# A change to a kernel

A Trainium2 kernel in Tile. Each change is traced through the code before it is run; then its result is given, and at the end why.

## The inputs

From the reference program:

~~~python
D_MODEL = 1024
BATCH = 1
SEQ = 256
DEPTH = 2
NORM_EPS = 1e-6
MASK_VALUE = -1e30
D_FF = 2816
N_BRANCHES = 4
BRANCH_WIDTH = 512
HG_HEADS = 4
HG_KDIM = 128
HG_VDIM = BRANCH_WIDTH // HG_HEADS
HG_CHUNK = 64
S5_GROUP = 16
S5_GROUPS = BRANCH_WIDTH // S5_GROUP
S5_STATE = 64
S5_DT_MIN = 1e-3
S5_DT_MAX = 1e-1
CONV_CH = BRANCH_WIDTH
CONV_WIDTH = 31
ATT_HEAD_DIM = 128
ATT_CONFIGS = ((128, 1), (512, 4), (2048, 16))
ATT_GROUPS = len(ATT_CONFIGS)
ATT_HEADS_PER_GROUP = BRANCH_WIDTH // ATT_HEAD_DIM
ATT_HEADS = ATT_GROUPS * ATT_HEADS_PER_GROUP
ATT_QBLOCK = 128
ROPE_THETA = 500000.0
ROPE_DIM = ATT_HEAD_DIM // 4
IN_SPLITS = (HG_HEADS * HG_KDIM, HG_HEADS * HG_KDIM, HG_HEADS * HG_VDIM, HG_HEADS * HG_VDIM,
             BRANCH_WIDTH, 2 * CONV_CH, 3 * ATT_HEADS * ATT_HEAD_DIM, N_BRANCHES * D_MODEL)
IN_WIDTH = int(sum(IN_SPLITS))
IN_SPLIT_POINTS = tuple(int(v) for v in np.cumsum(IN_SPLITS)[:-1])
kernel_name = 'hybrid_gated_parallel_mixers'
~~~

The reference program's inputs, by name, type and shape:

~~~text
x: float32 [1, 256, 1024]
positions: int32 [1, 256]
ffn1_norm: float32 [2, 1024]
ffn1_w_gate: float32 [2, 1024, 2816]
ffn1_w_up: float32 [2, 1024, 2816]
ffn1_w_down: float32 [2, 2816, 1024]
mix_norm: float32 [2, 1024]
w_in: float32 [2, 1024, 12288]
hg_lb_logits: float32 [2, 512]
hg_gnorm: float32 [2, 512]
s5_a_re: float32 [2, 32, 64]
s5_a_im: float32 [2, 32, 64]
s5_log_dt: float32 [2, 32]
s5_b_re: float32 [2, 32, 64, 16]
s5_b_im: float32 [2, 32, 64, 16]
s5_c_re: float32 [2, 32, 16, 64]
s5_c_im: float32 [2, 32, 16, 64]
s5_d: float32 [2, 512]
s5_w_glu: float32 [2, 512, 1024]
conv_w: float32 [2, 31, 512]
conv_b: float32 [2, 512]
conv_ln_g: float32 [2, 512]
conv_ln_b: float32 [2, 512]
w_branch: float32 [2, 4, 512, 1024]
w_out: float32 [2, 1024, 1024]
ffn2_norm: float32 [2, 1024]
ffn2_w_gate: float32 [2, 1024, 2816]
ffn2_w_up: float32 [2, 1024, 2816]
ffn2_w_down: float32 [2, 2816, 1024]
final_norm: float32 [1024]
~~~

## The kernel

This version passes the check below. Parts that the changes do not touch are left out, as marked.

~~~python
import math
from collections import deque
from contextlib import ExitStack
import numpy as np
import concourse.bass as bass
import concourse.tile as tile
from concourse import mybir
from concourse._compat import with_exitstack
from concourse.masks import make_identity
F32 = mybir.dt.float32
FR = mybir.dt.float32r
I32 = mybir.dt.int32
AF = mybir.ActivationFunctionType
ALU = mybir.AluOpType
AX = mybir.AxisListType
P = 128
DM = 1024
DFF = 2816
DEPTH = 2
EPS = 1e-6
NEG = -1e30
SC = 128.0 ** -0.5
W_COLS = 12288
C_Q, C_F, C_I, C_G, C_U, C_CA, C_CB, C_ATT, C_GATE = 0, 512, 1024, 1536, 2048, 2560, 3072, 3584, 8192
NW = 5
NRAW = 4
NHEAP = 23
LAG = 2.4
GO = -1
EARLY = 0.0
NHALF = 10
TWO_PI = 2.0 * math.pi
CW1 = 6.28125
CW2 = float(np.float32(TWO_PI - CW1) - np.float32(np.fmod(np.float32(TWO_PI - CW1), 2.0 ** -20)))
CW3 = TWO_PI - CW1 - CW2
MAGIC = 12582912.0
class Paced:
    def __init__(self, engine, cost):
        self.engine, self.cost, self.at = engine, cost, 0.0
    def __getattr__(self, name):
        f = getattr(self.engine, name)
        if name == "dma_start":
            return f
        def call(*args, **kw):
            self.at += self.cost(name, args)
            return f(*args, **kw)
        return call
def size(ap):
    return math.prod(ap.shape[1:])
def dve_cost(name, args):
    n = size(args[0])
    if name == "tensor_copy" or name == "tensor_scalar" and n > 64:
        return 0.08 + n / 1600
    return 0.1 + n / 960
def act_cost(name, args):
    return 0.1 + size(args[0]) / 1150
def pe_cost(name, args):
    if name == "transpose":
        return 0.11
    n = size(args[2])
    return max(0.107, n / 2370 * (1 if args[2].dtype == FR else 4))
class Stream:
    def __init__(self, nc, pool, groups, act, dve):
        self.nc, self.pool, self.act, self.dve = nc, pool, act, dve
        self.loads, self.slots = [], []
        for loads, slots in groups:
            base = len(self.loads)
            self.loads += loads
            self.slots += [(base + i, view) for i, view in slots]
        self.left = [0] * len(self.loads)
        for i, _ in self.slots:
            self.left[i] += 1
        self.raw = {}
        self.n_load = self.n_high = self.n_split = self.n_taken = self.n_done = 0
        self.ready = deque()
    def load(self):
        while self.n_load < len(self.loads) and len(self.raw) < NRAW:
            parts, k = self.loads[self.n_load]
            raw = self.pool.tile([P, 2048], F32, tag="raw", name=f"raw{self.n_load}", bufs=NRAW)
            raw = raw.rearrange("p (k f) -> p k f", k=k)
            for src, c0, n in parts:
                self.nc.sync.dma_start(raw[:, :, c0:c0 + n], src)
            self.raw[self.n_load] = raw
            self.n_load += 1
    def high(self):
        if self.n_high >= len(self.slots) or self.n_high - self.n_done > NW or self.n_high > self.n_split:
            return
        i, view = self.slots[self.n_high]
        src = view(self.raw[i])
        hi = self.pool.tile([P, 1024], FR, tag="whi", name=f"whi{self.n_high}", bufs=NW + 1)
        hv = hi.rearrange("p (k f) -> p k f", k=src.shape[1])
        self.act.activation(hv, src, AF.Copy)
        self.half = (i, src, hv)
        self.n_high += 1
    def pump(self, n=1):
        for _ in range(n):
            self.load()
            if self.n_high == self.n_split:
                self.high()
            if self.n_high == self.n_split or self.n_split - self.n_done >= NW:
                return
            i, src, hv = self.half
            lo = self.pool.tile([P, 1024], FR, tag="wlo", name=f"wlo{self.n_split}", bufs=NW)
            lv = lo.rearrange("p (k f) -> p k f", k=src.shape[1])
            self.dve.tensor_tensor(lv, src, hv.bitcast(F32), op=ALU.subtract)
            self.ready.append((hv, lv))
            self.n_split += 1
            self.left[i] -= 1
            if not self.left[i]:
                del self.raw[i]
            self.load()
            self.high()
    def take(self):
        while not self.ready:
            before = self.n_split
            self.pump()
            assert self.n_split > before
        self.n_taken += 1
        return self.ready.popleft()
    def done(self, n=1):
        self.n_done += n
        assert self.n_done <= self.n_taken
@with_exitstack
def trunk(ctx, tc, x_in, positions, ffn1_norm, ffn1_w_gate, ffn1_w_up, ffn1_w_down, mix_norm, w_in,
          hg_lb_logits, hg_gnorm, s5_a_re, s5_a_im, s5_log_dt, s5_b_re, s5_b_im, s5_c_re, s5_c_im,
          s5_d, s5_w_glu, conv_w, conv_b, conv_ln_g, conv_ln_b, w_branch, w_out, ffn2_norm,
          ffn2_w_gate, ffn2_w_up, ffn2_w_down, final_norm, out, dbg=None):
    nc = tc.nc
    V, S, T, G = Paced(nc.vector, dve_cost), Paced(nc.scalar, act_cost), Paced(nc.tensor, pe_cost), nc.gpsimd
    ctx.enter_context(tc.manual_schedule())
    sb = ctx.enter_context(tc.tile_pool(name="sb", bufs=1))
    ps = ctx.enter_context(tc.tile_pool(name="ps", bufs=1, space=bass.MemoryType.PSUM))
    dr = ctx.enter_context(tc.tile_pool(name="dr", bufs=1, space=bass.MemoryType.DRAM))
    def const(shape, name, dtype=F32):
        return sb.tile(shape, dtype, tag=name, name=name, bufs=1)
    def H(shape, name, dtype=F32):
        return sb.tile(shape, dtype, tag="heap", name=name, bufs=NHEAP)
    def H2(shape, name, dtype=F32):
        return sb.tile(shape, dtype, tag="half", name=name, bufs=NHALF)
    U8 = mybir.dt.uint8
    def acc_bank(name):
        return ps.tile([P, 512], F32, tag="acc", name=name, bufs=4)
    def tr_bank(name):
        return ps.tile([P, 512], F32, tag="mx", name=name, bufs=4)
    def mx_bank(name):
        return ps.tile([P, 512], F32, tag="mx", name=name, bufs=4)
    def tiny(shape, name, bufs=4):
        return sb.tile(shape, F32, tag=name, name=name, bufs=bufs)
    def split(hi, lo, src, eng_hi=None):
        S.activation(hi, src, AF.Copy)
        V.tensor_tensor(lo, src, hi.bitcast(F32), op=ALU.subtract)
    groups = []
    def rows_of(w, r0, n, c0, w_):
        return w[r0:r0 + n, c0:c0 + w_].rearrange("(k p) f -> p k f", p=P)
    def g_tok(w, pieces):
        loads = []
        for i in range(2):
            parts, at = [], 0
            for c0, n in pieces:
                parts.append((rows_of(w, 512 * i, 512, c0, n), at, n))
                at += n
            loads.append((parts, 4))
        groups.append((loads, [(i, lambda r, j=j: r[:, 2 * j:2 * j + 2, :]) for i in range(2) for j in range(2)]))
    def g_feat(w, c0, n=512):
        if n == 512:
            loads = [([(rows_of(w, 512 * i, 512, c0, 512), 0, 512)], 4) for i in range(2)]
            groups.append((loads, [(i, lambda r, j=j: r[:, :, 256 * j:256 * j + 256])
                                   for j in range(2) for i in range(2)]))
        else:
            loads = [([(rows_of(w, 0, 1024, c0, 256), 0, 256)], 8)]
            groups.append((loads, [(0, lambda r, j=j: r[:, 4 * j:4 * j + 4, :]) for j in range(2)]))
    def g_rows_feat(w, order):
        for h in range(2):
# ... lines 174 to 176 left out
            i = 0
            while i < 4:
                j = i + 1
                while j < 4 and cols[j] == cols[j - 1] + 1:
                    j += 1
                parts.append((rows_of(w, 0, 512, P * cols[i], P * (j - i)), P * i, P * (j - i)))
                i = j
            groups.append(([(parts, 4)], [(0, lambda r, j=j: r[:, :, 256 * j:256 * j + 256]) for j in range(2)]))
    def g_rows(w):
        for i in range(w.shape[0] // 256):
            groups.append(([([(rows_of(w, 256 * i, 256, 0, 1024), 0, 1024)], 2)],
                           [(0, lambda r, j=j: r[:, j:j + 1, :]) for j in range(2)]))
    FFC = [(i * 512, 512) for i in range(5)] + [(2560, 256)]
    def g_ffn(wg, wu, wd):
        for c0, n in FFC:
            for w in (wg, wu):
                if c0 == 0:
                    g_tok(w, [(0, 512)])
                else:
                    g_feat(w, c0, n)
        g_rows(wd)
    GLU_ORDER = [(i, 4 + i) for i in range(4)]
    BR_ORDER = [(2 * i, 2 * i + 1) for i in range(4)]
    PIECES = [(k, h, g) for h in range(4) for k in range(3) for g in range(3)]
    def att_runs(i):
        return [(C_ATT + 1536 * k + 512 * g + P * h, P) for k, h, g in PIECES[4 * i:4 * i + 4]]
    ORDER = [("i",), ("u",), ("f",), ("q",), ("g",)] + [("att", i) for i in range(9)] + [("b",), ("a",)] + \
        [("gate", 0), ("branch", 0), ("gate", 1), ("glu",), ("branch", 1), ("gate", 3), ("branch", 3),
         ("gate", 2), ("branch", 2)]
    SIMPLE = {"i": C_I, "u": C_U, "b": C_CB, "a": C_CA, "q": C_Q, "f": C_F, "g": C_G}
    for l in range(DEPTH):
        g_ffn(ffn1_w_gate[l], ffn1_w_up[l], ffn1_w_down[l])
        for what, *arg in ORDER:
            if what in "ig":
                g_tok(w_in[l], [(SIMPLE[what], 512)])
            elif what in SIMPLE:
                g_feat(w_in[l], SIMPLE[what])
            elif what == "att":
                g_tok(w_in[l], att_runs(arg[0]))
            elif what == "gate":
                for half in range(2):
                    g_feat(w_in[l], C_GATE + 1024 * arg[0] + 512 * half)
            elif what == "glu":
                g_rows_feat(s5_w_glu[l], GLU_ORDER)
            else:
                g_rows_feat(w_branch[l, arg[0]], BR_ORDER)
        for half in range(2):
            g_tok(w_out[l], [(512 * half, 512)])
        g_ffn(ffn2_w_gate[l], ffn2_w_up[l], ffn2_w_down[l])
    ws = Stream(nc, sb, groups, S, V)
    side = []
    def start(gen, late=0):
        job = [late, gen, False, 0]
        side.append(job)
        side.sort(key=lambda j: j[0])
        return job
    def step(job):
        at = [e.at for e in (V, S)]
        try:
            ticks = next(job[1]) or 0
        except StopIteration:
            side.remove(job)
            return False
        job[2] = ticks == GO
        if not job[2]:
            job[3] = max([e.at + 0.25 for e, a in zip((V, S), at) if e.at > a] + [T.at + 2.6 * ticks]) - EARLY
        return True
    def room():
        return V.at - T.at < LAG and S.at - T.at < LAG
    def finish(job):
        while job in side:
            for j in list(side):
                step(j)
    free = [3]
    def grab(n=1):
        while free[0] < n:
            yield
        free[0] -= n
    def drop(n=1):
        free[0] += n
    def tick(quiet=False):
        ws.pump()
        V.at, S.at = max(V.at, T.at), max(S.at, T.at)
        for job in list(side):
            if quiet or not room():
                return
            if job[2] or job[3] <= T.at:
                while step(job) and job[2] and room():
                    pass
    ident = const([P, P], "ident")
    make_identity(nc, ident)
    x = [const([P, DM], f"x{t}") for t in range(2)]
    for t in range(2):
        nc.scalar.dma_start(x[t], x_in[0, t * P:(t + 1) * P, :])
    gain_src = []
    for l in range(DEPTH):
        gain_src += [ffn1_norm[l], mix_norm[l], ffn2_norm[l]]
    gain_src.append(final_norm)
    gains = {}
    def load_gain(n):
        if n < len(gain_src) and n not in gains:
            g = H([P, DM], f"gain{n}")
            src = gain_src[n]
            nc.scalar.dma_start(g, bass.AP(tensor=src.tensor, offset=src.offset, ap=[[0, P], [1, DM]]))
            gains[n] = g
    load_gain(0)
    ws.load()
    neghalf = const([P, 1], "neghalf")
    G.memset(neghalf, -0.5)
    halfpi = const([P, 1], "halfpi")
    G.memset(halfpi, math.pi / 2)
    NV = 32
    rows = H2([P, P], "rows")
    r0 = 0
    col = {}
    for key, src in (("lb", hg_lb_logits), ("cb", conv_b), ("lg", conv_ln_g), ("lbn", conv_ln_b)):
        nc.scalar.dma_start(rows[r0:r0 + 8, :], src.rearrange("l (b p) -> (l b) p", p=P))
        col[key] = r0
        r0 += 8
    rows5 = H2([96, P], "rows5")
    nc.scalar.dma_start(rows5[0:32, :], s5_a_re.rearrange("l (j g) p -> (l j) (g p)", g=2))
    nc.scalar.dma_start(rows5[32:64, :], s5_a_im.rearrange("l (j g) p -> (l j) (g p)", g=2))
    ldt2 = const([96, 2], "ldt2")
    nc.scalar.dma_start(ldt2[64:96, :], s5_log_dt.rearrange("l (j g) -> (l j) g", g=2))
    rowsw = [H2([124, P], f"rowsw{l}") for l in range(DEPTH)]
    for l in range(DEPTH):
        nc.scalar.dma_start(rowsw[l], conv_w[l].rearrange("w (b p) -> (w b) p", p=P))
    posr = H2([2, P], "posr", I32)
    nc.scalar.dma_start(posr, positions.rearrange("o (b p) -> (o b) p", p=P))
    vcol = const([P, NV], "vcol")
    cw = [const([P, 31, 4], f"cw{l}") for l in range(DEPTH)]
    s5p = const([P, 96], "s5p")
    lbc = const([P, 4], "lbc")
    omlb = const([P, 4], "omlb")
    omlbs = const([P, 4], "omlbs")
    cosd = const([P, 2, 32], "cosd")
    sind = const([P, 2, 32], "sind")
    amask = const([P, 3, 256], "amask")
    hmask = const([P, 7, 64], "hmask", mybir.dt.uint8)
    def range_reduce(dst, src, tag):
        k = H2(list(src.shape), "rr_k" + tag)
        V.tensor_scalar(k, src, 1.0 / TWO_PI, None, op0=ALU.mult)
        V.tensor_scalar(k, k, MAGIC, None, op0=ALU.add)
        V.tensor_scalar(k, k, MAGIC, None, op0=ALU.subtract)
        V.scalar_tensor_tensor(dst, k, -CW1, src, op0=ALU.mult, op1=ALU.add)
        V.scalar_tensor_tensor(dst, k, -CW2, dst, op0=ALU.mult, op1=ALU.add)
        V.scalar_tensor_tensor(dst, k, -CW3, dst, op0=ALU.mult, op1=ALU.add)
        V.tensor_scalar(dst, dst, math.pi, -math.pi, op0=ALU.min, op1=ALU.max)
    s5v = {}
    def prepare():
        dd = H([P, 3, 256], "dd", I32)
        di = H([P, 3, 256], "di", I32)
        lev = H2([P, 4, P], "lev", I32)
        G.iota(dd[:, 0, :], pattern=[[-1, 256]], base=P, channel_multiplier=1)
        yield
        V.tensor_scalar(di[:, 1, :], dd[:, 0, :], 3, None, op0=ALU.bitwise_and)
        V.tensor_scalar(di[:, 2, :], dd[:, 0, :], 15, None, op0=ALU.bitwise_and)
        neg = H2([P, 256], "neg")
        V.tensor_scalar(neg, dd[:, 0, :], 0.0, NEG, op0=ALU.is_lt, op1=ALU.mult)
        for g in range(3):
            if g == 0:
                V.tensor_scalar(amask[:, g, :], dd[:, 0, :], 128.0, NEG, op0=ALU.is_gt, op1=ALU.mult)
            else:
                V.tensor_scalar(amask[:, g, :], di[:, g, :], 0.0, NEG, op0=ALU.not_equal, op1=ALU.mult)
            V.tensor_tensor(amask[:, g, :], amask[:, g, :], neg, op=ALU.min)
# ... lines 342 to 351 left out
        b = mx_bank("prep0")
        T.transpose(b[:, :NV], rows[:NV, :], ident[:NV, :NV])
        V.tensor_copy(vcol, b[:, :NV])
        yield
        for l in range(DEPTH):
            b = mx_bank(f"prepw{l}")
            T.transpose(b[:, :124], rowsw[l], ident[:124, :124])
            V.tensor_copy(cw[l].rearrange("p w b -> p (w b)"), b[:, :124])
            yield
        V.tensor_copy(rows5[64:96, :].rearrange("r (g p) -> r g p", g=2),
                      ldt2[64:96, :, None].to_broadcast([32, 2, 64]))
        yield
        b = mx_bank("prep5")
        T.transpose(b[:, :96], rows5, ident[:96, :96])
        V.tensor_copy(s5p, b[:, :96])
        posf = H2([2, P], "posf")
        V.tensor_copy(posf, posr)
        yield
        b = mx_bank("preppos")
        T.transpose(b[:, :2], posf, ident[:2, :2])
        pcol = tiny([P, 2], "pcol", 1)
        V.tensor_copy(pcol, b[:, :2])
        inv = np.float32(500000.0) ** (-np.arange(16, dtype=np.float32) / np.float32(16))
# ... lines 375 to 381 left out
        red = H2([P, 2, 16], "red")
        src = H2([P, 2, 16], "angc")
        V.tensor_copy(src, ang[:, :, 0, :])
        range_reduce(red, src, "rope")
        yield
        S.activation(sind[:, :, 16:32], red, AF.Sin)
# ... lines 388 to 391 left out
        yield
        e = tiny([P, 4, 4], "lbe", 1)
        l0, l1 = vcol[:, col["lb"]:col["lb"] + 4], vcol[:, col["lb"] + 4:col["lb"] + 8]
        V.tensor_tensor(e[:, 0], l0, l1, op=ALU.max)
        V.tensor_tensor(e[:, 1], l0, e[:, 0], op=ALU.subtract)
# ... lines 397 to 407 left out
        def t5(name):
            if name in ("mag", "cth", "sth", "zr", "zi"):
                return const([P, 32], "s5" + name)
            return t5t[:, t5n.setdefault(name, len(t5n)), :]
        are, aim, ldt = s5p[:, 0:32], s5p[:, 32:64], s5p[:, 64:96]
        dt, xr, mag, th, thr = t5("dt"), t5("xr"), t5("mag"), t5("th"), t5("thr")
        S.activation(dt, ldt, AF.Exp)
        V.tensor_tensor(xr, are, dt, op=ALU.mult)
# ... lines 416 to 420 left out
        S.activation(hs, thr, AF.Sin, scale=0.5)
        V.scalar_tensor_tensor(ab, thr, -1.0, thr, op0=ALU.mult, op1=ALU.max)
        S.activation(hc, ab, AF.Sin, bias=halfpi, scale=-0.5)
# ... lines 424 to 429 left out
        S.activation(th2, xr, AF.Tanh, scale=0.5)
# ... lines 431 to 443 left out
        V.tensor_tensor(t1, are, are, op=ALU.mult)
# ... lines 445 to 447 left out
        V.tensor_tensor(t1, m1, are, op=ALU.mult)
# ... lines 449 to 451 left out
        V.tensor_tensor(t1, abim, are, op=ALU.mult)
# ... lines 453 to 462 left out
    def s5_tables(l):
# ... lines 464 to 530 left out
        T.transpose(b[:, 0:16], dx.rearrange("h a i c -> h (a i c)"), ident[:16, :16])
        dcol = tiny([P, 16], "dcol", 1)
        V.tensor_copy(dcol, b[:, 0:16])
        ct = H2([P, 2, 16, 16], "ct")
        for k in range(2):
            b = mx_bank(f"s5c{k}")
            for a in range(4):
                for g in range(2):
                    T.matmul(b[64 * g:64 * g + 64, a * P:(a + 1) * P], craw[:, k, a, :], ident, start=True, stop=True)
            bv = b.rearrange("p (j g c) -> p j g c", g=2, c=16)
            for g in range(2):
                S.activation(ct[64 * g:64 * g + 64, k], bv[64 * g:64 * g + 64, :, g, :], AF.Copy)
            yield
        for half in range(2):
# ... lines 545 to 548 left out
            for k in range(2):
# ... lines 550 to 552 left out
                if k == 0:
                    V.tensor_tensor(C4[0][:, hs], u1, u2, op=ALU.subtract)
                else:
                    V.scalar_tensor_tensor(C4[1][:, hs], u1, -1.0, u2, op0=ALU.mult, op1=ALU.subtract)
                yield GO
        kb = [mx_bank(f"s5k{g}") for g in range(2)]
        for quarter in range(4):
            half, h0 = quarter // 2, 4 * (quarter % 2)
            hs = slice(4 * quarter, 4 * quarter + 4)
            CA = H2([P, 2, 4, 4, 16], "CA")
            BA = H2([P, 2, 4, 4, 16], "BA")
# ... lines 564 to 577 left out
        for g in range(2):
            bv = kb[g].rearrange("p (h s c) -> p s h c", h=8, s=4)
            for i in range(4):
                for i0 in range(i + 1):
                    if i0 == 0:
                        V.tensor_scalar(K4v[:, g, i], bv[:, i], mi[:, 0:1], None, op0=ALU.mult)
                    else:
                        V.scalar_tensor_tensor(K4v[:, g, i], bv[:, i - i0], mi[:, i0:i0 + 1], K4v[:, g, i],
                                               op0=ALU.mult, op1=ALU.add)
# ... lines 587 to 593 left out
        yield GO
        e = [tiny([P, 2, 16], f"s5e{i}", 1) for i in range(2)]
        V.tensor_copy(e[0][:, 0], cth)
        V.tensor_copy(e[0][:, 1], sth)
        i = 0
        def square(i):
            c_, s_, d = e[i][:, 0], e[i][:, 1], e[1 - i]
            V.tensor_tensor(tt[:, 0], c_, c_, op=ALU.mult)
            V.tensor_tensor(tt[:, 1], s_, s_, op=ALU.mult)
            V.tensor_tensor(d[:, 0], tt[:, 0], tt[:, 1], op=ALU.subtract)
            V.scalar_tensor_tensor(d[:, 1], c_, 2.0, s_, op0=ALU.mult, op1=ALU.mult)
            return 1 - i
# ... lines 606 to 609 left out
        n = 1
        while n < 64:
            cb, sb_ = (e[i][:, k, :, None].to_broadcast([P, 16, n]) for k in range(2))
            for k, op in ((0, ALU.subtract), (1, ALU.add)):
                u1, u2 = H2([P, 16, 32], "u1"), H2([P, 16, 32], "u2")
                V.tensor_tensor(u1[:, :, :n], ctab[:, :, :n], (cb, sb_)[k], op=ALU.mult)
                V.tensor_tensor(u2[:, :, :n], stab[:, :, :n], (sb_, cb)[k], op=ALU.mult)
                V.tensor_tensor((ctab, stab)[k][:, :, n:2 * n], u1[:, :, :n], u2[:, :, :n], op=op)
                if n > 4:
                    yield GO
            n *= 2
            if n < 64:
                i = square(i)
            yield GO
    def mm3(o, ah, al, bh, bl, first, last):
        T.matmul(o, ah, bh, start=first, stop=False)
        T.matmul(o, ah, bl, start=False, stop=False)
        T.matmul(o, al, bh, start=False, stop=last)
    def cols_tok(hT, evac, name, outer=False, between=None, before_last=None):
        banks = [acc_bank(f"{name}_t{t}") for t in range(2)]
        slots = []
        def part(t, s):
            hi, lo = slots[s]
            for k in range(2):
                kk = 2 * s + k
                hh, hl = hT[0][kk // 4], hT[1][kk // 4]
                tc_ = slice(t * P, (t + 1) * P)
                mm3(banks[t], hh[:, kk % 4, tc_], hl[:, kk % 4, tc_], hi[:, k, :], lo[:, k, :], kk == 0, kk == 7)
        if outer:
            for t in range(2):
                for s in range(4):
                    if t == 0:
                        slots.append(ws.take())
                    if t == 1 and s == 3 and before_last:
                        before_last()
                    part(t, s)
                    if t == 1:
                        ws.done()
                    if s == 1:
                        tick(True)
                evac(t, banks[t])
                tick(True)
                if t == 0 and between:
                    between()
        else:
            for s in range(4):
                slots.append(ws.take())
                for t in range(2):
                    part(t, s)
                    if s == 3:
                        if t == 1:
                            ws.done()
                        evac(t, banks[t])
                if s < 3:
                    ws.done()
                tick()
    def cols_feat(hT, evac, name, n=512):
        for half in range(n // 256):
            slots = [ws.take() for _ in range(2)]
            bank = acc_bank(f"{name}_h{half}")
            for fb in range(2):
                fs = slice(fb * P, (fb + 1) * P)
                for kk in range(8):
                    hi, lo = slots[kk // 4]
                    mm3(bank[:, fb * 256:(fb + 1) * 256], hi[:, kk % 4, fs], lo[:, kk % 4, fs],
                        hT[0][kk // 4][:, kk % 4, :], hT[1][kk // 4][:, kk % 4, :], kk == 0, kk == 7)
                if fb == 0:
                    tick()
            ws.done(2)
            evac(half, bank)
            tick()
    def rows_feat(yT, evac, name, slots=(0, 1, 2, 3)):
        for i in range(4):
            bank = acc_bank(f"{name}_{i}")
            hi, lo = ws.take()
            for fb in range(2):
                fs = slice(fb * P, (fb + 1) * P)
                for k in range(4):
                    mm3(bank[:, fb * 256:(fb + 1) * 256], hi[:, k, fs], lo[:, k, fs],
                        yT[0][:, slots[k], :], yT[1][:, slots[k], :], k == 0, k == 3)
            ws.done()
            evac(i, bank)
            tick()
    norm_no = [0]
    def norm_stats(t):
        ss = tiny([P, 2], "ss")
        junk = H2([P, 512], "junk")
        for n in range(2):
            S.activation(junk, x[t][:, n * 512:(n + 1) * 512], AF.Square, scale=1.0 / 32.0, accum_out=ss[:, n:n + 1])
        var = tiny([P, 2], "var")
        V.scalar_tensor_tensor(var[:, 0:1], ss[:, 0:1], EPS, ss[:, 1:2], op0=ALU.add, op1=ALU.add)
        G.tensor_tensor(var[:, 1:2], var[:, 0:1], neghalf, op=ALU.pow)
        return var[:, 1:2]
    def norm_rows(t, rstd, n):
        xn = H([P, DM], f"xn{n}_{t}")
        for b in range(2):
            bs = slice(512 * b, 512 * b + 512)
            V.scalar_tensor_tensor(xn[:, bs], x[t][:, bs], rstd, gains[n][:, bs], op0=ALU.mult, op1=ALU.mult)
        return xn
    def norm_turn(t, xn, n, hT):
        for b in range(2):
            bank = tr_bank(f"xT{n}_{t}{b}")
            for i in range(4):
                f = 4 * b + i
                T.transpose(bank[:, i * P:(i + 1) * P], xn[:, f * P:(f + 1) * P], ident)
            bv = bank.rearrange("p (k f) -> p k f", k=4)
            split(hT[0][b][:, :, t * P:(t + 1) * P], hT[1][b][:, :, t * P:(t + 1) * P], bv)
    class Norm:
        def __init__(self, final=False):
            self.n, self.final = norm_no[0], final
            norm_no[0] += 1
            self.xn = {}
            if not final:
                self.hT = ([H([P, 4, 256], f"hTh{self.n}_{b}", FR) for b in range(2)],
                           [H([P, 4, 256], f"hTl{self.n}_{b}", FR) for b in range(2)])
        def rows(self, t):
            rstd = norm_stats(t)
            self.xn[t] = norm_rows(t, rstd, self.n)
            if self.final:
                nc.sync.dma_start(out[0, t * P:(t + 1) * P, :], self.xn[t])
            if t == 1:
                del gains[self.n]
        def turn(self, t):
            if t in self.xn and not self.final:
                norm_turn(t, self.xn.pop(t), self.n, self.hT)
    def ffn(norm, tail):
        hT = norm.hT
        gT = ([], [])
        waiting = deque()
        for c, (c0, n) in enumerate(FFC):
            gh = H([P, 4, 256], f"gh{c}", FR) if n == 512 else H2([P, 2, 256], f"gh{c}", FR)
            gl = H([P, 4, 256], f"gl{c}", FR) if n == 512 else H2([P, 2, 256], f"gl{c}", FR)
            gT[0].append(gh)
            gT[1].append(gl)
            sg = {}
            if c == 0:
                def ev_gate(t, bank):
                    sg[t] = H2([P, 512], f"sg{t}")
                    S.activation(sg[t], bank, AF.Silu)
                def ev_up(t, bank, gh=gh, gl=gl, sg=sg):
                    V.tensor_tensor(sg[t], bank, sg[t], op=ALU.mult)
                    g = sg[t]
                    def turn():
                        yield
                        b = tr_bank(f"gT{t}")
                        for i in range(4):
                            T.transpose(b[:, i * P:(i + 1) * P], g[:, i * P:(i + 1) * P], ident)
                        split(gh[:, :, t * P:(t + 1) * P], gl[:, :, t * P:(t + 1) * P],
                              b.rearrange("p (k f) -> p k f", k=4))
                    start(turn())
                cols_tok(hT, ev_gate, "gate0", outer=True, between=lambda: norm.turn(1))
                cols_tok(hT, ev_up, "up0")
            else:
                def ev_gate(h, bank):
                    sg[h] = H2([P, 512], f"sg{h}")
                    S.activation(sg[h], bank, AF.Silu)
                def ev_up(h, bank, gh=gh, gl=gl):
                    V.tensor_tensor(sg[h], bank, sg[h], op=ALU.mult)
                    split(gh[:, 2 * h:2 * h + 2, :], gl[:, 2 * h:2 * h + 2, :],
                          sg[h].rearrange("p (k f) -> p k f", k=2))
                cols_feat(hT, ev_gate, f"gate{c}", n)
                cols_feat(hT, ev_up, f"up{c}", n)
        acc = [[acc_bank(f"down{t}{n}") for n in range(2)] for t in range(2)]
        NK, TAIL = 22, 5
        late = []
        def down(t, k, slot):
            hi, lo = slot
            gh, gl = gT[0][k // 4], gT[1][k // 4]
            tc_ = slice(t * P, (t + 1) * P)
            for n in range(2):
                ns = slice(n * 512, (n + 1) * 512)
                mm3(acc[t][n], gh[:, k % 4, tc_], gl[:, k % 4, tc_], hi[:, 0, ns], lo[:, 0, ns], k == 0, k == NK - 1)
        for k in range(NK - TAIL):
            slot = ws.take()
            down(0, k, slot)
            down(1, k, slot)
            ws.done()
            tick()
        for t in range(2):
            for i, k in enumerate(range(NK - TAIL, NK)):
                if t == 0:
                    late.append(ws.take())
                elif i == TAIL - 1:
                    tail.norm.turn(0)
                down(t, k, late[i])
                if t == 1:
                    ws.done()
                    tick(True)
            tail.rows(t, acc[t], 0.5)
    class Tail:
        def __init__(self, final=False):
            self.norm, self.final = None, final
        def rows(self, t, acc, scale):
            if t == 0:
                self.norm = Norm(self.final)
                load_gain(self.norm.n)
            for i in range(2):
                V.scalar_tensor_tensor(x[t][:, i * 512:(i + 1) * 512], acc[i], scale, x[t][:, i * 512:(i + 1) * 512],
                                       op0=ALU.mult, op1=ALU.add)
            self.norm.rows(t)
    def mixers(l, norm, tail):
        hT = norm.hT
        yT = {}
        m = {}
        gnb = H2([P, 512], "gnb")
        gsrc = hg_gnorm[l]
        nc.scalar.dma_start(gnb, bass.AP(tensor=gsrc.tensor, offset=gsrc.offset, ap=[[0, P], [1, 512]]))
        def pair(name):
            return H([P, 4, 256], name + "h", FR), H([P, 4, 256], name + "l", FR)
        def hgrn():
            qT, kT, Pm = m["qT"], m["kT"], m["lf"]
            while "s5" not in m:
                yield
            K = H([P, 4, 256], "KL")
# ... lines 824 to 826 left out
            def halves(a, mm):
                return a.rearrange("p h t -> p (h t)").rearrange("p (n s m) -> p n s m", s=2, m=mm)
            ERs, ELs = {}, {}
            def decays(lev):
# ... lines 831 to 838 left out
                if lev >= 6:
                    for i in range(nb):
                        S.activation(EL[:, i, :], Pv[:, i, 0, :], AF.Exp, bias=Pv[:, i, 0, mm - 1:mm], scale=-1.0)
                elif lev > 0:
                    V.tensor_tensor(EL, tot, Pv[:, :, 0, :], op=ALU.subtract)
                    S.activation(EL, EL, AF.Exp)
                if lev < 7:
                    V.tensor_tensor(Pv[:, :, 1, :], Pv[:, :, 1, :], tot, op=ALU.add)
            def factors(lev):
                kv, qv, Kv = (halves(a, 1 << lev) for a in (kT, qT, K))
                V.tensor_tensor(ERs[lev], ERs[lev], qv[:, :, 1, :], op=ALU.mult)
                if lev > 0:
                    V.tensor_tensor(Kv[:, :, 0, :], ELs.pop(lev), kv[:, :, 0, :], op=ALU.mult)
            yield
            for half in range(2):
                yield from grab()
                b = mx_bank(f"hd{half}")
                for p4 in range(4):
                    p8 = 4 * half + p4
                    h, blk = p8 // 2, p8 % 2
                    T.matmul(b[:, p4 * P:(p4 + 1) * P], kT[:, h, blk * P:(blk + 1) * P],
                             qT[:, h, blk * P:(blk + 1) * P], start=True, stop=True)
                if half == 0:
                    decays(0)
                else:
                    factors(0)
                yield
# ... lines 866 to 868 left out
            for lev in range(8):
# ... lines 870 to 873 left out
                if lev < 7:
                    for p8 in range(8):
                        h, blk = p8 // 2, p8 % 2
                        T.matmul(b[:, p8 * 64:(p8 + 1) * 64], K[:, h, blk * P:(blk + 1) * P],
                                 ERf[:, p8 * 64:(p8 + 1) * 64], start=True, stop=True)
                    decays(lev + 1)
                else:
                    for h in range(4):
                        T.matmul(b[:, h * P:(h + 1) * P], K[:, h, 0:P], ERf[:, h * P:(h + 1) * P],
                                 start=True, stop=True)
                yield
                if lev < 7:
# ... lines 886 to 890 left out
                    factors(lev + 1)
                else:
                    ax = H2([P, 4, P], "attx")
                    S.activation(ax, b.rearrange("p (h t) -> p h t", h=4), AF.Copy)
                drop()
                yield
            while "sg" not in m:
                yield
            v, sgn = m.pop("v"), m.pop("sg")
            yT[0] = pair("yA")
            for t in range(2):
                yield from grab()
                b = mx_bank(f"ho{t}")
                for h in range(4):
                    hs = slice(h * P, (h + 1) * P)
                    T.matmul(b[:, hs], at[:, 2 * h + t, :], v[:, t, hs], start=True, stop=(t == 0))
                    if t:
                        T.matmul(b[:, hs], ax[:, h, :], v[:, 0, hs], start=False, stop=True)
# ... lines 909 to 929 left out
        def s5():
            ctab, stab, B4, C4, K4 = tab.pop(l)
            ud = dr.tile([P, 4, 256], F32, tag=f"ud{l}", name=f"ud{l}", bufs=1)
            nc.scalar.dma_start(ud, m.pop("uT"))
            yield 4
            U = H([P, 16, 64], "U")
# ... lines 936 to 959 left out
            W = [H([P, 16, 64], f"W{k}") for k in range(2)]
# ... lines 961 to 985 left out
            X = [H([P, 16, 64], "X0"), W[0]]
# ... lines 987 to 1017 left out
            zd = dr.tile([P, 16, 64], F32, tag=f"zd{l}", name=f"zd{l}", bufs=1)
# ... lines 1019 to 1078 left out
        def rope_turn(raw, pieces, name):
# ... lines 1080 to 1082 left out
            A = tiny([P, 2, 4, 32], "ropeA", 1)[:, :, :n]
            B = tiny([P, 2, 4, 32], "ropeB", 1)[:, :, :n]
# ... lines 1085 to 1126 left out
        def attend(h):
# ... lines 1128 to 1132 left out
            for qb in range(2):
# ... lines 1134 to 1170 left out
                def pv(i0, part, pT):
                    for i, (g, kb) in enumerate(part):
                        T.matmul(bo[:, 0:P], pT[:, i, :], v[:, kb, g * P:(g + 1) * P],
                                 start=(i0 + i == 0), stop=(i0 + i == len(blocks) - 1))
                for i0 in range(0, len(blocks), 3):
                    part = blocks[i0:i0 + 3]
                    b = tr_bank("pTb")
# ... lines 1178 to 1196 left out
        def ev_i(t, bank):
            if t == 0:
                m["v"] = H([P, 2, 512], "hv")
            S.activation(m["v"][:, t, :], bank, AF.Copy)
        def two(bank):
            return bank.rearrange("p (k f) -> p k f", k=2)
        def ev_u(h, bank):
            if h == 0:
                m["uT"] = H([P, 4, 256], "uT")
            S.activation(m["uT"][:, 2 * h:2 * h + 2, :].rearrange("p k (i n) -> p k n i", i=4),
                         bank.rearrange("p (k n i) -> p k n i", k=2, i=4), AF.Copy)
        def ev_q(h, bank):
            if h == 0:
                m["qT"] = H([P, 4, 256], "qT")
            S.activation(m["qT"][:, 2 * h:2 * h + 2, :], two(bank), AF.Silu)
        def ev_g(t, bank):
            if t == 0:
                m["sg"] = H([P, 2, 512], "hsg")
            S.activation(m["sg"][:, t, :], bank, AF.Silu)
            V.tensor_tensor(m["sg"][:, t, :], m["sg"][:, t, :], gnb, op=ALU.mult)
        def ev_b(h, bank):
            m["sb", h] = H2([P, 512], f"cvb{h}")
            S.activation(m["sb", h], bank, AF.Sigmoid)
        def ev_a(h, bank):
            if h == 0:
                m["z"] = H([P, 4, 256], "cz")
            V.tensor_tensor(m["z"][:, 2 * h:2 * h + 2, :], two(bank), two(m["sb", h]), op=ALU.mult)
        def ev_f(h, bank):
# ... lines 1225 to 1231 left out
            if l == 0:
                V.tensor_scalar(kT[:, hs, :], kT[:, hs, :], SC, None, op0=ALU.mult)
            else:
                for i in (2 * h, 2 * h + 1):
                    S.activation(kT[:, i, :], kT[:, i, :], AF.Copy, scale=omlbs[:, i:i + 1])
# ... lines 1237 to 1241 left out
        def attend_all(h, before):
            while before in side:
                yield
            yield from attend(h)
        merged = mT = None
        gt = None
        for what, *arg in ORDER:
            if what in "ig":
                cols_tok(hT, ev[what], "p" + what, outer=(what == "i"), between=lambda: norm.turn(1))
            elif what in SIMPLE:
                cols_feat(hT, ev[what], "p" + what)
                if what == "u":
                    gens[1] = start(s5())
                elif what == "q":
                    gens[0] = start(hgrn(), 2)
                elif what == "a":
                    gens[2] = start(conv(), 3)
            elif what == "att":
                ci = arg[0]
                cols_tok(hT, ev_att(ci), f"att{ci}")
                for h in range(4):
                    if (9 * h + 8) // 4 == ci:
                        gens[3] = start(attend_all(h, gens.get(3)), 1)
            elif what == "gate":
                gt = [H([P, 4, 256], f"gate{arg[0]}_{i}") for i in range(2)]
                for half in range(2):
                    def ev_gt(h, bank):
                        S.activation(gt[half][:, 2 * h:2 * h + 2, :], two(bank), AF.Sigmoid)
                    cols_feat(hT, ev_gt, f"pgt{arg[0]}{half}")
            elif what == "glu":
                finish(gens[1])
                yT[1] = pair("yB")
                def ev_glu(i, bank):
                    sgm, ym = H2([P, 256], "glus"), H2([P, 256], "glum")
                    S.activation(sgm, bank[:, 256:512], AF.Sigmoid)
                    V.tensor_tensor(ym.rearrange("p (n i) -> p i n", i=4), bank[:, 0:256].rearrange("p (i n) -> p i n", i=4),
                                    sgm.rearrange("p (i n) -> p i n", i=4), op=ALU.mult)
                    split(yT[1][0][:, i, :], yT[1][1][:, i, :], ym)
                rows_feat(m.pop("zT"), ev_glu, "glu", slots=(0, 2, 1, 3))
            else:
                b = arg[0]
                finish(gens[b])
                first, last = merged is None, b == 2
                if first:
                    merged = [H([P, 4, 256], f"mrg{i}") for i in range(2)]
                if last:
                    mT = ([H([P, 4, 256], f"mTh{i}", FR) for i in range(2)],
                          [H([P, 4, 256], f"mTl{i}", FR) for i in range(2)])
                def ev_br(i, bank):
                    cs = slice(2 * (i % 2), 2 * (i % 2) + 2)
                    dst, gv = merged[i // 2][:, cs, :], gt[i // 2][:, cs, :]
                    if first:
                        V.tensor_tensor(dst, two(bank), gv, op=ALU.mult)
                    else:
                        V.tensor_tensor(gv, two(bank), gv, op=ALU.mult)
                        V.tensor_tensor(dst, dst, gv, op=ALU.add)
                    if last:
                        split(mT[0][i // 2][:, cs, :], mT[1][i // 2][:, cs, :], dst)
                rows_feat(yT.pop(b), ev_br, f"br{b}")
        hold = {}
        for half in range(2):
            def ev_o(t, bank):
                hold[t, half] = bank
                if half == 1:
                    tail.rows(t, [hold[t, 0], hold[t, 1]], 1.0)
            cols_tok(mT, ev_o, f"po{half}", outer=(half == 1), before_last=lambda: tail.norm.turn(0))
    ws.pump(NW)
    norm = Norm()
    for t in range(2):
        norm.rows(t)
        if t == 0:
            norm.turn(t)
    g_prep = start(prepare())
    for l in range(DEPTH):
        def tables(l=l):
            while g_prep in side:
                yield
            yield from s5_tables(l)
        g_tab = start(tables())
        for i, phase in enumerate((ffn, mixers, ffn)):
            tail = Tail(final=(l == DEPTH - 1 and i == 2))
            if phase is mixers:
                finish(g_prep)
                finish(g_tab)
                mixers(l, norm, tail)
            else:
                ffn(norm, tail)
            norm = tail.norm
_INS = ['x', 'positions', 'ffn1_norm', 'ffn1_w_gate', 'ffn1_w_up', 'ffn1_w_down', 'mix_norm', 'w_in',
        'hg_lb_logits', 'hg_gnorm', 's5_a_re', 's5_a_im', 's5_log_dt', 's5_b_re', 's5_b_im', 's5_c_re',
        's5_c_im', 's5_d', 's5_w_glu', 'conv_w', 'conv_b', 'conv_ln_g', 'conv_ln_b', 'w_branch', 'w_out',
        'ffn2_norm', 'ffn2_w_gate', 'ffn2_w_up', 'ffn2_w_down', 'final_norm']
_OUTS = [((1, 256, 1024), 'float32')]
def kernel(**inputs):
    import numpy as _np
    import concourse.bacc as _bacc
    import concourse.tile as _tile
    from concourse import mybir as _mybir
    from concourse.bass_utils import run_bass_kernel_spmd as _run
    nc = _bacc.Bacc("TRN2", target_bir_lowering=False, num_devices=1)
    arrays, args = {}, []
    for name in _INS:
        a = _np.ascontiguousarray(inputs[name])
        arrays[f"in_{name}_dram"] = a
        args.append(nc.dram_tensor(f"in_{name}_dram", a.shape, _mybir.dt.from_np(a.dtype), kind="ExternalInput").ap())
    for i, (shape, dtype) in enumerate(_OUTS):
        dt = _mybir.dt.from_np(_np.dtype(dtype))
        args.append(nc.dram_tensor(f"out_{i}_dram", shape, dt, kind="ExternalOutput").ap())
    with _tile.TileContext(nc) as tc:
        trunk(tc, *args)
    r = _run(nc, [arrays], core_ids=[0])
    got = tuple(r.results[0][f"out_{i}_dram"] for i in range(len(_OUTS)))
    return got[0]
~~~

## The check

Each version is built for the chip and then run in the instruction-level simulator with its race detector on. The run must end, and the outputs must be finite and agree with the reference within bounds. A version can fail by a data race, a semaphore race, a deadlock, NaN or inf, wrong values, a read of memory that it has not written, or a refusal by the build. The simulator fills memory that was never written with NaN and refuses most reads of bytes that still belong to an earlier tile. Tile gives a tile its slot at its first write; tiles of one tag take their slots in the order in which the code first writes them, while other ready work may be reordered; a deadlock over slots is found when the kernel is built.

## Change 1, to the kernel above

~~~diff
--- before.py
+++ after.py
@@ -26,6 +26,7 @@
 NRAW = 4
 NHEAP = 23
 LAG = 2.4
+TAIL = 5
 GO = -1
 EARLY = 0.0
 NHALF = 10
@@ -73,8 +74,8 @@
         self.raw = {}
         self.n_load = self.n_high = self.n_split = self.n_taken = self.n_done = 0
         self.ready = deque()
-    def load(self):
-        while self.n_load < len(self.loads) and len(self.raw) < NRAW:
+    def load(self, n=NRAW):
+        while self.n_load < len(self.loads) and len(self.raw) < n:
             parts, k = self.loads[self.n_load]
             raw = self.pool.tile([P, 2048], F32, tag="raw", name=f"raw{self.n_load}", bufs=NRAW)
             raw = raw.rearrange("p (k f) -> p k f", k=k)
@@ -266,8 +267,7 @@
     ident = const([P, P], "ident")
     make_identity(nc, ident)
     x = [const([P, DM], f"x{t}") for t in range(2)]
-    for t in range(2):
-        nc.scalar.dma_start(x[t], x_in[0, t * P:(t + 1) * P, :])
+    nc.sync.dma_start(x[0], x_in[0, 0:P, :])
     gain_src = []
     for l in range(DEPTH):
         gain_src += [ffn1_norm[l], mix_norm[l], ffn2_norm[l]]
@@ -277,9 +277,11 @@
         if n < len(gain_src) and n not in gains:
             g = H([P, DM], f"gain{n}")
             src = gain_src[n]
-            nc.scalar.dma_start(g, bass.AP(tensor=src.tensor, offset=src.offset, ap=[[0, P], [1, DM]]))
+            (nc.scalar if n else nc.sync).dma_start(g, bass.AP(tensor=src.tensor, offset=src.offset, ap=[[0, P], [1, DM]]))
             gains[n] = g
     load_gain(0)
+    ws.load(1)
+    nc.sync.dma_start(x[1], x_in[0, P:2 * P, :])
     ws.load()
     neghalf = const([P, 1], "neghalf")
     G.memset(neghalf, -0.5)
@@ -289,20 +291,22 @@
     rows = H2([P, P], "rows")
     r0 = 0
     col = {}
-    for key, src in (("lb", hg_lb_logits), ("cb", conv_b), ("lg", conv_ln_g), ("lbn", conv_ln_b)):
-        nc.scalar.dma_start(rows[r0:r0 + 8, :], src.rearrange("l (b p) -> (l b) p", p=P))
+    for key in ("lb", "cb", "lg", "lbn"):
         col[key] = r0
         r0 += 8
     rows5 = H2([96, P], "rows5")
-    nc.scalar.dma_start(rows5[0:32, :], s5_a_re.rearrange("l (j g) p -> (l j) (g p)", g=2))
-    nc.scalar.dma_start(rows5[32:64, :], s5_a_im.rearrange("l (j g) p -> (l j) (g p)", g=2))
     ldt2 = const([96, 2], "ldt2")
-    nc.scalar.dma_start(ldt2[64:96, :], s5_log_dt.rearrange("l (j g) -> (l j) g", g=2))
     rowsw = [H2([124, P], f"rowsw{l}") for l in range(DEPTH)]
-    for l in range(DEPTH):
-        nc.scalar.dma_start(rowsw[l], conv_w[l].rearrange("w (b p) -> (w b) p", p=P))
     posr = H2([2, P], "posr", I32)
-    nc.scalar.dma_start(posr, positions.rearrange("o (b p) -> (o b) p", p=P))
+    def load_rows():
+        for key, src in (("lb", hg_lb_logits), ("cb", conv_b), ("lg", conv_ln_g), ("lbn", conv_ln_b)):
+            nc.scalar.dma_start(rows[col[key]:col[key] + 8, :], src.rearrange("l (b p) -> (l b) p", p=P))
+        nc.scalar.dma_start(rows5[0:32, :], s5_a_re.rearrange("l (j g) p -> (l j) (g p)", g=2))
+        nc.scalar.dma_start(rows5[32:64, :], s5_a_im.rearrange("l (j g) p -> (l j) (g p)", g=2))
+        nc.scalar.dma_start(ldt2[64:96, :], s5_log_dt.rearrange("l (j g) -> (l j) g", g=2))
+        for l in range(DEPTH):
+            nc.scalar.dma_start(rowsw[l], conv_w[l].rearrange("w (b p) -> (w b) p", p=P))
+        nc.scalar.dma_start(posr, positions.rearrange("o (b p) -> (o b) p", p=P))
     vcol = const([P, NV], "vcol")
     cw = [const([P, 31, 4], f"cw{l}") for l in range(DEPTH)]
     s5p = const([P, 96], "s5p")
@@ -645,10 +649,12 @@
                     part(t, s)
                     if t == 1:
                         ws.done()
-                    if s == 1:
+                        tick(True)
+                    elif s == 1:
                         tick(True)
                 evac(t, banks[t])
-                tick(True)
+                if t == 0:
+                    tick(True)
                 if t == 0 and between:
                     between()
         else:
@@ -770,7 +776,7 @@
                 cols_feat(hT, ev_gate, f"gate{c}", n)
                 cols_feat(hT, ev_up, f"up{c}", n)
         acc = [[acc_bank(f"down{t}{n}") for n in range(2)] for t in range(2)]
-        NK, TAIL = 22, 5
+        NK = 22
         late = []
         def down(t, k, slot):
             hi, lo = slot
@@ -1305,12 +1311,14 @@
                 if half == 1:
                     tail.rows(t, [hold[t, 0], hold[t, 1]], 1.0)
             cols_tok(mT, ev_o, f"po{half}", outer=(half == 1), before_last=lambda: tail.norm.turn(0))
-    ws.pump(NW)
+    S.activation(tiny([P, 1], "warm", 1), neghalf, AF.Silu)
     norm = Norm()
-    for t in range(2):
-        norm.rows(t)
-        if t == 0:
-            norm.turn(t)
+    norm.rows(0)
+    norm.turn(0)
+    ws.pump(2)
+    norm.rows(1)
+    ws.pump(2)
+    load_rows()
     g_prep = start(prepare())
     for l in range(DEPTH):
         def tables(l=l):
~~~

### Trace

1. The diff, in order.
 - `TAIL = 5` becomes a module constant; the local in `ffn` goes.
 - `Stream.load` gains a limit `n=NRAW` (tag `raw`, 4 slots).
 - `x[0]`, gain 0 and `x[1]` move from the scalar queue to sync, around a new `ws.load(1)`.
 - The loads of `rows`, `rows5`, `ldt2`, `rowsw` and `posr` move into `load_rows()`, called after the first norm (all but `ldt2` are of tag `half`, 10 slots).
 - `cols_tok(outer=True)` ticks quietly after every `ws.done()` of t=1, and no longer after the t=1 evac.
 - The prologue: `ws.pump(NW)` goes, a `warm` activation is added, and two `ws.pump(2)` surround `norm.rows(1)`.

2. `TAIL`. Its readers are `range(NK - TAIL)` and `range(NK - TAIL, NK)`, 17 and 5 trips, plus `i == TAIL - 1`. `class Tail` is another name, and no printed assignment inside `ffn` shadows the global. Values are as before.

3. `ws.load(1)`. `raw` is empty, so 0 < 1 loads raw0; then 1 < 1 is false. The later `ws.load()` brings raw1 to raw3, and at 4 it stops. `n_load` runs 0, 1, 4, so no load is repeated or skipped, and first writes of tag `raw` keep code order. The sync queue holds x0, gain0, raw0, x1, raw1, raw2, raw3; each has a free slot on the first trip, so nothing there blocks.

4. Are `x` and gain 0 written before they are read? `norm.rows(0)` reads `x[0]` and `gains[0]`; both DMAs precede it in the code, and the full partition ranges `0:P` and `P:2 * P` are covered. `norm.rows(1)` reads `x[1]`, also loaded earlier. Tile makes the waits per tile, so the change of issuing queue loses none. The expression `(nc.scalar if n else nc.sync)` sends only gain 0 to sync; both queues may carry a plain broadcast-source copy.

5. Does anything read the small rows before `load_rows()`? Their readers are in `prepare`. `prepare` is started after `load_rows()`, and a generator body runs only through `step`, from `tick` or `finish`. Between `make_identity` and `load_rows()` there are `ws.load`, `norm.rows`, `norm.turn` and `ws.pump`; none calls `tick`. The ranges: four keys at 0, 8, 16, 24 fill rows 0:32, and the transpose reads `rows[:NV, :]` with NV = 32. `rows5` 0:64 come by DMA and 64:96 by the VectorE copy from `ldt2[64:96]`. `col` is still filled eagerly. Every byte read is written, under the same name.

6. Could the later first write upset tag `half`? Formerly rows, rows5, rowsw0, rowsw1, posr took five slots and the two `junk` tiles two more. Now junk0 and junk1 come first, then the five: seven of ten either way. The tile objects are made early, but a slot is taken at the first write, so the order is junk0, junk1, rows, rows5, rowsw0, rowsw1, posr. The junk tiles have no later access, so their slots come free when the ACT squares end. The loads of these five tiles on the scalar queue find free slots, so no slot wait stops ACT.

7. Prologue pumps. First pump: load no-op, `high()` makes hi0, lo0 is written, n_split = 1, then `high()` makes hi1. After the two calls: n_split = 4, n_high = 5, n_done = 0. Hi slots 0-4 of 6 and lo slots 0-3 of 5 are in use. raw0 and raw1 (two views each) are freed after splits 2 and 4; raw4 and raw5 then wait only for VectorE subtractions already emitted. `take` for gate0 finds four ready, one fewer than the old five.

8. gate0, outer. At t=0 s=1 `tick(True)` pumps: n_split 5, hi5 made since 5 - 0 > 5 is false. The tick after evac 0: 5 - 0 >= NW, return. At t=1 s=0: `part(1, 0)` is emitted, then done, n_done = 1, tick: 5 - 1 = 4 < 5, lo5 takes lo slot 0 and hi6 takes hi slot 0, both last read by `part(0,0)` and `part(1,0)`, which are already on the PE queue. The next trips go the same way: n_done 2, lo6 in slot 1. At s=3, n_done = 4, lo8 reuses slot 3, whose reader `part(1, 3)` precedes. So no write waits on a matmul emitted behind it.

9. Does the evac, now after the last pump, form a cycle? The pump puts ACT and VectorE work in front of `evac(1, banks[1])`. That work waits on raw DMAs and on PE reads already emitted; PE's own queue up to there needs only earlier work, such as hi and lo. The evac follows freely. The removed `tick` after t=1 evac carried no wait, only pacing and a pump, and the next `take` pumps if nothing is ready.

10. `po1` uses `before_last`: at t=1 s=3 `tail.norm.turn(0)` needs `tail.norm` and `xn[0]`. `evac(0)` calls `tail.rows(0, ...)`, which creates both before t=1 starts. `tail.rows(1)` still comes after `part(1, 3)`. The four `acc` banks held by po0 and po1 are unchanged.

11. Take's assertion in the `ffn` tail: four late slots undone with none ready gives n_split - n_done = 4, so the fifth can be split. The limits did not move, and pumping more often cannot pass them.

12. `warm`: ACT reads `neghalf`, which `G.memset` wrote over all 128 rows, and writes a [P, 1] fp32 SBUF tile of its own tag. `act_cost` finds size 1. Both operands lie in SBUF, and Silu is used elsewhere. The result has no reader, so nothing waits on it. Its growth is a few bytes; the SBUF total cannot be formed, since many allocations are left out.

13. Pacing: V.at and S.at after the prologue differ, and quiet ticks pump oftener, so side jobs may be emitted at other points. `grab` guards shared `mx` banks only where it is called, and `finish` still drains prep, tables and mixers. Whether a shifted interleaving could exhaust `heap` or `half` depends partly on left-out bodies (prepare, hgrn, attend, conv); the printed lines show no such case.

14. Weighing: every moved load still precedes its reader, the ring arithmetic holds, and no wait is removed. The riskiest changed access is lo5 and hi6 being refilled already at s=0 of the t=1 loop, closed by `part(t, s)` standing before `ws.done()`. The remaining doubt is the altered side-job timing. The forecast is a pass.

Verdict before the run: it passes the check (chance of passing: 88 in 100).

### Result

The version deadlocked.

~~~text
DeadlockException: Deadlock detected!
Tile raw5_85 (needed by I-86, InstDMACopy from kernel.py::83) is waiting for a slot of tag 'raw' of pool 'sb' (bufs=4); all of that tag's slots are held by raw1_77, raw2_79, raw3_81, raw4_83.
If the tiles on a line above must be live at the same time, raise bufs= for their tag or give some of them another tag.
  line 1358, in kernel: with _tile.TileContext(nc) as tc:
~~~

## Trying a fix

The message has the load of raw5 (tile raw5_85, I-86) waiting while raw1_77, raw2_79, raw3_81 and raw4_83 hold the four slots of `raw`. The tile numbers rise by two, so no activation or subtract stands between these loads: one call of `load` emitted them all. The new parameter `n` is overwritten by `for src, c0, n in parts:`. `ws.load(1)` admits raw0, then `n` is 512 and `len(self.raw) < n` stays true. raw4 takes the slot of raw0 before any view of it is read; raw5 finds no slot, and the readers that would free raw1 come later in the code. Step 3 missed this shadowing. The default call suffers the same. The repair must keep the limit under a name that the loop does not bind. Of the other printed `n` parameters, none is rebound before its use.

~~~diff
--- before.py
+++ after.py
@@ -75,6 +75,6 @@
         self.n_load = self.n_high = self.n_split = self.n_taken = self.n_done = 0
         self.ready = deque()
-    def load(self, n=NRAW):
-        while self.n_load < len(self.loads) and len(self.raw) < n:
+    def load(self, limit=NRAW):
+        while self.n_load < len(self.loads) and len(self.raw) < limit:
             parts, k = self.loads[self.n_load]
             raw = self.pool.tile([P, 2048], F32, tag="raw", name=f"raw{self.n_load}", bufs=NRAW)
~~~

`limit` is not assigned in the loop, so `ws.load(1)` stops at raw0 and later calls stop at four live raws. raw4 is then emitted only after the second subtract of raw0, and raw5 after that of raw1. No allocation or count is added. The left risk is what the first fault hid: the denser quiet ticks and the moved small loads may shift side jobs over `heap`, `half` or `mx`. The printed hi and lo ring arithmetic holds, so a pass is expected. Chance of passing: 90 in 100.

The patched version passed the check.

The pass confirms that a limit the loop cannot rebind cures the fault and keeps the whole change; the patched version was not run on a chip. No order is added. "raw4 takes the slot of raw0 before any view of it is read" is false: raw4's load is emitted first, but the slot passes only after raw0's readers. "stays true" covers the early loads; `n` takes each load's last piece width.

## Why change 1 failed

A `for` target in Python binds an ordinary local name of the function, so it replaces a parameter of that name. That rule decides the case and is read from the code. Before the change the test used the constant `NRAW`, which nothing in the body rebinds.

That the readers come later in the code does not by itself close a cycle, since they run on ACT and VectorE and not on the sync queue. The likely link is `x[1]`. Its DMA stands on the sync queue behind the surplus loads, and `norm.rows(1)` reads `x[1]`. The remaining activation and the subtractions that read the second raw tile belong to the second `ws.pump(2)`, behind `norm.rows(1)`. With the limit kept, `x[1]` stands directly behind the first raw load.

On a chip. The build stops while the instructions are being ordered, so no program exists and nothing reaches a chip.

The trace in hindsight. Step 3 went wrong: "`raw` is empty, so 0 < 1 loads raw0; then 1 < 1 is false." It assumed that `n` still held the argument on the second test. The body between the two tests is printed in the kernel and unchanged by the diff; running it by hand for the first load gives 1 < 512.

Its sync order, x0, gain0, raw0, x1, raw1, raw2, raw3, is false for the same reason: raw1 to raw5 and later loads precede x1. So are "`n_load` runs 0, 1, 4" and "nothing there blocks": the later `ws.load()` finds far more than four tiles in `raw` and loads nothing. Step 7 inherits the error: "raw4 and raw5 then wait only for VectorE subtractions already emitted" fails, since both DMAs were emitted before any subtraction. Step 14's "the ring arithmetic holds" falls with step 3 for tag `raw`. The hi and lo counts of steps 7 and 8 recount correctly for a working limit, which the patched version has.

To carry over. When a change turns a constant in a loop test into a parameter, check that no statement in the loop body, including a `for` target, rebinds that name, and evaluate the test a second time with the rebound value.
